# A change to a kernel

A Trainium2 kernel in raw Bass. Each change is traced through the code before it is run; then its result is given, and at the end why.

## The inputs

From the reference program:

~~~python
D_MODEL = 1024
BATCH = 1
SEQ = 256
DEPTH = 2
GRID_W = 64
CTX_LEN = 256
HEAD_DIM = 64
ROPE_PAIRS_PER_AXIS = HEAD_DIM // 4
ROPE_THETA = 10000.0
EPS = 1e-6
Q_BLOCK = 128
NA_HEADS = 8
WIN_ROWS = 8
WIN_COLS = 16
GQA_HEADS = 8
GQA_KV_HEADS = 2
NA_W = NA_HEADS * HEAD_DIM
GQA_Q_W = GQA_HEADS * HEAD_DIM
GQA_KV_W = GQA_KV_HEADS * HEAD_DIM
AB_SPLITS = [NA_W, 2 * NA_W, 3 * NA_W, 3 * NA_W + GQA_Q_W, 3 * NA_W + GQA_Q_W + GQA_KV_W]
AB_IN = 3 * NA_W + GQA_Q_W + 2 * GQA_KV_W
AB_OUT = NA_W + GQA_Q_W
DIFF_HEADS = D_MODEL // (2 * HEAD_DIM)
DIFF_W = DIFF_HEADS * 2 * HEAD_DIM
DIFF_IN = 3 * DIFF_W
N_EXPERTS = 64
TOP_K = 8
D_EXPERT = D_MODEL // 4
ROUTED_SCALE = 2.5
MOE_BLOCK = 128
N_EVEN = (DEPTH + 1) // 2
N_ODD = DEPTH // 2
kernel_name = 'hybrid_na_gqa_diffattn_moe_dit'
_drawn_inputs = setup_inputs
def setup_inputs(seed: int = 0) -> dict:
    key = jax.random.key(seed)
    keys = jax.random.split(key, 29)
    D, E, F = D_MODEL, N_EXPERTS, D_EXPERT
    def normal(i, shape, scale):
        return jax.random.normal(keys[i], shape, jnp.float32) * scale
    def gain(i, shape):
        return 1.0 + normal(i, shape, 0.05)
    return {
        'x': normal(0, (BATCH, SEQ, D), 1.0),
        'c': normal(1, (BATCH, D), 1.0),
        'ctx': normal(2, (BATCH, CTX_LEN, D), 1.0),
        'c_ctx': normal(3, (D,), 1.0),
        'ada_w': normal(4, (DEPTH, D, 6 * D), 0.5 * D ** -0.5),
        'ada_b': normal(5, (DEPTH, 6 * D), 0.02),
        'norm_mix': gain(6, (DEPTH, D)),
        'norm_ffn': gain(7, (DEPTH, D)),
        'ab_w_in': normal(8, (N_EVEN, D, AB_IN), D ** -0.5),
        'ab_w_out': normal(9, (N_EVEN, AB_OUT, D), AB_OUT ** -0.5),
        'na_rpb': normal(10, (N_EVEN, NA_HEADS, 2 * WIN_ROWS - 1, 2 * WIN_COLS - 1), 0.05),
        'gqa_q_gain': gain(11, (N_EVEN, HEAD_DIM)),
        'gqa_k_gain': gain(12, (N_EVEN, HEAD_DIM)),
        'diff_w_in': normal(13, (N_ODD, D, DIFF_IN), D ** -0.5),
        'diff_w_out': normal(14, (N_ODD, DIFF_W, D), DIFF_W ** -0.5),
        'diff_lq1': normal(15, (N_ODD, HEAD_DIM), 0.1),
        'diff_lk1': normal(16, (N_ODD, HEAD_DIM), 0.1),
        'diff_lq2': normal(17, (N_ODD, HEAD_DIM), 0.1),
        'diff_lk2': normal(18, (N_ODD, HEAD_DIM), 0.1),
        'diff_sub_gain': gain(19, (N_ODD, 2 * HEAD_DIM)),
        'router_w': normal(20, (DEPTH, D, E), D ** -0.5),
        'router_bias': normal(21, (DEPTH, E), 0.01),
        'expert_w_gate': normal(22, (DEPTH, E, D, F), D ** -0.5),
        'expert_w_up': normal(23, (DEPTH, E, D, F), D ** -0.5),
        'expert_w_down': normal(24, (DEPTH, E, F, D), F ** -0.5),
        'shared_w_gate': normal(25, (DEPTH, D, F), D ** -0.5),
        'shared_w_up': normal(26, (DEPTH, D, F), D ** -0.5),
        'shared_w_down': normal(27, (DEPTH, F, D), F ** -0.5),
        'final_norm': gain(28, (D,)),
    }
def setup_inputs(seed=0):
    import zlib
    import numpy as np
    out = dict(_drawn_inputs(seed))
    spreads = {}
    factors = {'na_rpb': 8.0,
     'gqa_q_gain': 5.254,
     'gqa_k_gain': 6.732,
     'diff_lk1': 2.781,
     'diff_lk2': 3.674,
     'diff_sub_gain': 3.006}
    for name, (base, spread) in spreads.items():
        noise = np.random.default_rng([zlib.crc32(name.encode()), seed]).standard_normal(out[name].shape)
        drawn = base * np.exp(spread * noise) if base else spread * noise
        out[name] = jnp.asarray(drawn.astype(out[name].dtype))
    for name, factor in factors.items():
        out[name] = (out[name] * factor).astype(out[name].dtype)
    return out
~~~

## The kernel

This version passes the check below. Parts that the changes do not touch are left out, as marked.

~~~python
from contextlib import ExitStack
import numpy as np
import concourse.bass as bass
from concourse import mybir
F32 = mybir.dt.float32
BF16 = mybir.dt.bfloat16
I32 = mybir.dt.int32
ALU = mybir.AluOpType
ACT = mybir.ActivationFunctionType
AX = mybir.AxisListType.X
P = 128
D = 1024
KD = D // P
CTX = 256
LAT = 256
# ... lines 16 to 23 left out
DIFF_HEADS = 8
# ... lines 25 to 32 left out
STREAMS = 2
TILES = (CTX + LAT) // P
# ... lines 35 to 42 left out
for _name, _n in (("ident", P), ("pick", 2), ("flip", P), ("before", P), ("ones", P), ("iota", 512), ("fours", P // 4),
                  ("na_mask", GRID_W), ("cos", 2 * ROPE), ("sin", 2 * ROPE), ("tok_hi", TILES),
# ... lines 45 to 55 left out
BATCH = 4
class Plan:
    def __init__(self, caps, rings, groups):
# ... lines 59 to 73 left out
        self.at = {rank: q for q, rank in enumerate(self.seq)}
# ... lines 75 to 78 left out
    def tiles(self, n):
# ... lines 80 to 82 left out
        if len(set(ranks)) == 1:
            return [(self.at[ranks[0]], 0, SLOTS)]
        if ranks[0] == ranks[1] and ranks[2] == ranks[3]:
            return [(self.at[ranks[0]], 0, 2 * UNIT), (self.at[ranks[2]], 2 * UNIT, 2 * UNIT)]
        return [(self.at[rank], UNIT * i, UNIT) for i, rank in enumerate(ranks)]
# ... lines 88 to 99 left out
    def places(self):
        places, at = {}, 0
        for name, row in self.table().items():
            places[name] = (at, at + len(row))
            at += len(row)
        places["key_col"] = (at, at + 1)
        places["fold"] = (at + 1, at + 1 + E)
        return places, at + 1 + E
# ... lines 108 to 138 left out
def constants():
# ... lines 140 to 169 left out
    put("tok_hi", np.tile(P * np.arange(TILES) - BIG, (P, 1)))
# ... lines 171 to 176 left out
        self.core, self.nc, self.name, self.sems = core, core.nc, name, []
# ... lines 178 to 207 left out
BLOCK = 512
STREAM = 4
AB_FIRST = 3
class Stream:
# ... lines 212 to 227 left out
    def feed(self, sp, upto, first, used=None):
        for n in range(self.fed, upto):
            if n - STREAM >= first:
                sp.wait_ge(*used(n - STREAM - first))
            src = self.blocks[n]
            sp.dma_start(self.at(n)[:, :, 0:src.shape[-1]], src).then_inc(self.loaded[n % STREAM], 16)
        self.fed = max(self.fed, upto)
    def at(self, n):
        return self.wb[:, n % STREAM, :].rearrange("p (k n) -> p k n", n=BLOCK)
    def take(self, pe, n):
        pe.wait_ge(self.loaded[n % STREAM], 16 * (n // STREAM + 1))
        return self.at(n)
class Core:
    def __init__(self, nc, ctx, a):
# ... lines 242 to 245 left out
        self.x = sb("x_res", [P, TILES, D])
# ... lines 247 to 249 left out
        self.amp = sb("amp", [P, 2, 2, STREAMS, KD])
        self.hT = sb("hT", [P, KD, TILES * P])
# ... lines 252 to 254 left out
        self.stream = Stream(nc, self.wb, a)
        self.ps = ctx.enter_context(nc.psum_tensor("ps", [P, 8, 512], F32))
# ... lines 257 to 262 left out
    def gate_column(self, layer, which, stream, k):
        return self.mod[:, layer, (2 + 3 * which) * KD + k, stream:stream + 1]
    def shift_column(self, layer, which, stream, k):
        return self.mod[:, layer, 3 * which * KD + k, stream:stream + 1]
class Modulation:
    def __init__(self, core, st, jobs, first, sum_banks, col_banks):
        self.core, self.jobs, self.first = core, jobs, first
# ... lines 270 to 275 left out
    def pe_sums(self, pe, n):
        core, nc = self.core, self.core.nc
        w = core.stream.take(pe, self.first + n)
        if n >= len(self.sum_banks):
            pe.wait_ge(self.part_ready, n - len(self.sum_banks) + 1)
        bank = self.sum_banks[n % len(self.sum_banks)]
        for k in range(KD):
            g = 32 * (k % 4)
            mm = nc.tensor.matmul(core.ps[g:g + 32, bank, :], core.silu[:, k, :], w[:, k, :], start=k < 4,
                                  stop=k >= 4, skip_group_check=True, tile_position=(0, g))
        mm.then_inc(self.sums_ready, 1)
    def pe_columns(self, pe, n):
        core, nc = self.core, self.core.nc
# ... lines 289 to 291 left out
        bank = self.col_banks[n % len(self.col_banks)]
        for j in range(4):
            mm = nc.tensor.matmul(core.ps[:, bank, 2 * j:2 * j + 2], self.part[:, n % 2, j * P:(j + 1) * P],
                                  core.c("pick"), start=True, stop=True)
        mm.then_inc(self.colsum_ready, 1)
    def dve_part(self, dve, n):
# ... lines 298 to 300 left out
        bank = self.sum_banks[n % len(self.sum_banks)]
        self.core.nc.vector.tensor_copy(self.part[:, n % 2, :], self.core.ps[:, bank, :]).then_inc(self.part_ready, 1)
# ... lines 303 to 312 left out
    def dve_finish_layer(self, link, layer):
        core, nc = self.core, self.core.nc
        per = BLOCK // P
        mine = [b for l, b in self.jobs if l == layer]
        lo, hi = per * min(mine), per * (max(mine) + 1)
        for s in range(STREAMS):
            m = core.mod[:, layer, lo:hi, s]
            link(nc.vector.tensor_tensor(m, m, core.cols[:, 6 * KD * layer + lo:6 * KD * layer + hi], ALU.add))
        for which in range(2):
            at = (3 * which + 1) * KD
            if not lo <= at < hi:
                continue
            gain = core.cols[:, 12 * KD + 16 * which + KD * layer:][:, 0:KD]
            for s in range(STREAMS):
                link(nc.vector.scalar_tensor_tensor(out=core.amp[:, layer, which, s, :],
                                                    in0=core.mod[:, layer, at:at + KD, s], scalar=1.0,
                                                    in1=gain, op0=ALU.add, op1=ALU.mult))
PARTS = 4
class LateModulation(Modulation):
    def __init__(self, core, st, jobs, first, bank, rows):
        self.core, self.jobs, self.first, self.bank = core, jobs, first, bank
# ... lines 334 to 342 left out
    def pe_sums(self, pe, n):
        core, nc = self.core, self.core.nc
        w = core.stream.take(pe, self.first + n)
# ... lines 346 to 350 left out
        for k in range(KD):
            g = 32 * (k % 4)
            mm = nc.tensor.matmul(core.ps[g:g + 32, self.bank, :], core.silu[:, k, :], w[:, k, :], start=k < 4,
                                  stop=k >= 4, skip_group_check=True, tile_position=(0, g))
        mm.then_inc(self.sums_ready, 1)
    def dve_part(self, dve, n):
# ... lines 357 to 359 left out
        self.core.nc.vector.tensor_copy(self.part[n % PARTS], self.core.ps[:, self.bank, :]).then_inc(self.part_ready, 1)
    def act_rows(self, act, n):
        layer, _ = self.jobs[n]
        at = 8 * self.of[layer].index(n)
        act.wait_ge(self.part_ready, n + 1)
        for s in range(STREAMS):
            act.dma_start(self.rows[layer][at + 4 * s:at + 4 * s + 4, :],
                          self.part[n % PARTS][s:s + 97:32, :]).then_inc(self.rows_in[n % PARTS], 16)
    def pe_turn(self, pe, layer):
        core, nc = self.core, self.core.nc
# ... lines 370 to 374 left out
        for j in range(4):
            mm = nc.tensor.matmul(core.ps[:, self.bank, 2 * blocks * j:2 * blocks * (j + 1)],
# ... lines 377 to 379 left out
    def dve_layer(self, dve, layer, link):
        at, blocks = self.layers.index(layer), len(self.of[layer])
        dve.wait_ge(self.layer_turned, at + 1)
        first = self.jobs[self.of[layer][0]][1]
        out = self.core.mod[:, layer, 4 * first:4 * (first + blocks), :].rearrange("p (n j) s -> p j n s", j=4)
        turned = self.core.ps[:, self.bank, 0:8 * blocks].rearrange("p (j n s) -> p j n s", j=4, s=STREAMS)
        for j in range(4):
            ins = self.core.nc.vector.tensor_copy(out[:, j], turned[:, j])
        ins.then_inc(self.layer_taken, 1)
        dve.wait_ge(self.layer_taken, at + 1)
        self.dve_finish_layer(link, layer)
class RowNorm:
    def __init__(self, core, st, tiles):
        self.core, self.tiles = core, tiles
        self.ss, self.rs = st.sb("ss", [P, TILES]), st.sb("rs", [P, 3, TILES])
        self.sq_ready, self.var_ready, self.root_ready = st.sem("sq"), st.sem("var"), st.sem("root")
        self.row_ready, self.inverse = st.sem("row"), st.sem("inverse")
    def act_square(self, act, i):
        self.core.nc.scalar.activation(self.core.xn[:, i, :], self.core.x[:, self.tiles[i], :], ACT.Square,
                                       accum_out=self.ss[:, i:i + 1]).then_inc(self.sq_ready, 1)
    def act_root(self, act, i):
        act.wait_ge(self.var_ready, i + 1)
        self.core.nc.scalar.activation(self.rs[:, 1, i:i + 1], self.rs[:, 0, i:i + 1],
                                       ACT.Sqrt).then_inc(self.root_ready, 1)
    def dve_rows(self, dve, i):
        nc, rs = self.core.nc, self.rs
        dve.wait_ge(self.sq_ready, i + 1)
        nc.vector.tensor_scalar(rs[:, 0, i:i + 1], self.ss[:, i:i + 1], 1.0 / D, EPS, ALU.mult,
                                ALU.add).then_inc(self.var_ready, 1)
        dve.wait_ge(self.root_ready, i + 1)
        nc.vector.reciprocal(rs[:, 2, i:i + 1], rs[:, 1, i:i + 1]).then_inc(self.inverse, 1)
        dve.wait_ge(self.inverse, i + 1)
        nc.vector.tensor_scalar(self.core.xn[:, i, :], self.core.x[:, self.tiles[i], :], rs[:, 2, i:i + 1], None,
                                ALU.mult).then_inc(self.row_ready, 1)
MOD_BLOCKS = 6 * D // BLOCK
MOD_FIRST = 2 * D // BLOCK
def modulation(core, a):
    nc = core.nc
    with Stage(core, "adaln") as st:
        rows = st.sb("rows", [P, P])
        hT = core.hT[:].rearrange("p k (s c) -> p k s c", s=STREAMS)
        early = CONST["pick"][1]
        items = [(s, k) for s in range(STREAMS) for k in range(KD)]
        on_act = lambda n: n % 8 in (2, 5, 7)
        turned, taken = st.sem("turned"), [st.sem("taken_dve"), st.sem("taken_act")]
        mod_ready, late_in = st.sem("mod_ready"), st.sem("late_in")
        cond = st.sb("cond", [P, STREAMS, KD])
        tmp = st.sb("tmp", [P, 2, STREAMS * KD])
        const_in, rows_in, cond_in = (st.sem(n) for n in ("const_in", "rows_in", "cond_in"))
# ... lines 429 to 447 stand in the diff
                sp.dma_start(rows[nb:nb + 16, :], a["norm_mix"].rearrange("l (j p) -> (l j) p", p=P)).then_inc(rows_in, 16)
                sp.dma_start(rows[nb + 16:nb + 32, :], a["norm_ffn"].rearrange("l (j p) -> (l j) p", p=P)).then_inc(rows_in, 16)
                core.stream.feed(sp, MOD_FIRST, 0, m.used)
                sp.dma_start(core.const[:, early:], a["consts"][:, early:CONST_W]).then_inc(late_in, 16)
                core.stream.feed(sp, MOD_FIRST + STREAM, 0, m.used)
                sp.wait_ge(late_in, 16)
            @block.scalar
            def _(act):
                act.wait_ge(cond_in, 32)
                nc.scalar.activation(tmp[:, 0, :], cond[:].rearrange("p s k -> p (s k)"), ACT.Exp,
                                     scale=-1.0).then_inc(e_ready, 1)
                for i in range(TILES):
# ... lines 460 to 509 stand in the diff
                link(nc.vector.reciprocal(tmp[:, 0, :], tmp[:, 1, :]))
                nc.vector.tensor_tensor(core.silu[:, :, 0:STREAMS].rearrange("p k s -> p s k"), cond[:],
                                        tmp[:, 0, :].rearrange("p (s k) -> p s k", s=STREAMS),
# ... lines 513 to 536 stand in the diff
    heads = pairs.shape[1]
    even, odd = pairs[:, :, :, 0], pairs[:, :, :, 1]
    t = [tmp[:, i, 0:heads * ROPE].rearrange("p (h r) -> p h r", h=heads) for i in range(4)]
    c = cos.rearrange("p (o r) -> p o r", o=1).to_broadcast([P, heads, ROPE])
    s = sin.rearrange("p (o r) -> p o r", o=1).to_broadcast([P, heads, ROPE])
    nc.vector.tensor_tensor(t[0], even, c, ALU.mult)
    nc.vector.tensor_tensor(t[1], odd, s, ALU.mult)
    nc.vector.tensor_tensor(t[2], even, s, ALU.mult)
    link(nc.vector.tensor_tensor(t[3], odd, c, ALU.mult))
    nc.vector.tensor_tensor(even, t[0], t[1], ALU.subtract)
    link(nc.vector.tensor_tensor(odd, t[2], t[3], ALU.add))
class QKNorm:
    ITEMS = [("q", c) for c in range(4)] + [("k", g) for g in range(GQA_KV)]
    def __init__(self, core, st, a, w):
        self.core, self.a, self.w = core, a, w
        self.gain = st.sb("gain", [P, 2, HEAD])
        self.sq = st.sb("sq", [P, TILES, GQA_HEADS * HEAD])
        self.ss = st.sb("ss", [P, 4, TILES * GQA_HEADS])
        self.sk = st.sb("sk", [P, 4, TILES * GQA_KV])
        self.tmp = st.sb("tmp", [P, 4, GQA_HEADS * ROPE])
        self.kdup = st.sb("kdup", [P, TILES, GQA_KV, 2, HEAD])
        self.gains_in, self.own = st.sem("gains_in"), st.sem("own")
        self.var_ready, self.root_ready = st.sem("var_ready"), st.sem("root_ready")
        self.qk_ready, self.turned = st.sem("qk_ready"), st.sem("turned")
        self.taken = [st.sem("taken_dve"), st.sem("taken_act")]
# ... lines 562 to 572 left out
    def act_take(self, act):
        for n in range(1, len(self.ITEMS), 2):
            act.wait_ge(self.turned, n + 1)
            self.core.nc.scalar.copy(*self.place(n)).then_inc(self.taken[1], 1)
    def dve_take(self, dve):
        for n in range(0, len(self.ITEMS), 2):
            dve.wait_ge(self.turned, n + 1)
            self.core.nc.vector.tensor_copy(*self.place(n)).then_inc(self.taken[0], 1)
    def dve_norm(self, dve):
        core, nc = self.core, self.core.nc
# ... lines 583 to 590 left out
        link(nc.vector.tensor_reduce(sk[:, 0, :].rearrange("p (t g) -> p t g", t=TILES),
# ... lines 592 to 599 left out
        for t in range(TILES):
# ... lines 601 to 613 left out
            if t < TILES - 1:
                link(ins)
        ins.then_inc(self.qk_ready, 1)
    def pe_turn(self, pe):
        nc = self.core.nc
        pe.wait_ge(self.qk_ready, 1)
        for n, (kind, c) in enumerate(self.ITEMS):
            for t in range(TILES):
# ... lines 622 to 624 left out
            mm.then_inc(self.turned, 1)
def project_even(core, a, w):
# ... lines 627 to 629 left out
    first = core.stream.start["ab_w_in"]
    with Stage(core, "proj0") as st:
        pad = st.sb("rpb_pad", [NA_HEADS * rows, P])
        rpb_sem, rpb_ready = st.pool_sem("rpb_sem"), st.sem("rpb_ready")
        summed, taken = st.sem("summed"), st.sem("taken")
        blocks = [3, 4, 0, 1, 2]
        items = [(b, j) for b in blocks for j in range(4)]
# ... lines 637 to 641 left out
        with nc.Block() as block:
            @block.sync
            def _(sp):
                qk.load(sp)
                core.stream.feed(sp, core.stream.end["ab_w_in_rest"] + STREAM, first, lambda b: (summed, 4 * b + 4))
# ... lines 647 to 666 left out
            def _(pe):
                for n, (b, j) in enumerate(items):
                    wb = core.stream.take(pe, first + blocks.index(b))
                    if n >= 8:
                        pe.wait_ge(taken, n - 7)
                    for k in range(KD):
                        if b < 2:
                            lhs, rhs = wb[:, k, j * P:(j + 1) * P], core.hT[:, k, :]
                        else:
                            lhs, rhs = core.hT[:, k, j * P:(j + 1) * P], wb[:, k, 0:widths[b]]
# ... lines 677 to 679 left out
                pe.wait_ge(taken, len(items))
                qk.pe_turn(pe)
            @block.vector
            def _(dve):
                dve.wait_ge(taken, 8)
# ... lines 685 to 687 left out
            def _(act):
                for n, (b, j) in enumerate(items):
# ... lines 690 to 692 left out
                    nc.scalar.activation(target(b, j), core.ps[:, n % 8, 0:widths[b]], ACT.Copy,
                                         scale=SCALE if b == 0 else 1.0).then_inc(taken, 1)
                qk.act_take(act)
def attend_even(core, w):
    nc = core.nc
    with Stage(core, "attn0") as st:
        p = st.sb("p", [P, 4, 512])
        pn = st.sb("pn", [P, 4, 512])
        pT = st.sb("pT", [P, 4, 4, CTX])
# ... lines 702 to 705 left out
        turned, pT_ready, summed, out_done = st.sem("turned"), st.sem("pT_ready"), st.sem("summed"), st.sem("out_done")
        own, rest_own = st.sem("own"), st.sem("rest_own")
        items = [(2 * c + e, s, i) for c in range(HEADS // 2) for s in range(STREAMS) for i in range(2) for e in range(2)]
        pairs = len(items) // 2
        rest = LateModulation(core, st, [(0, b) for b in range(MOD_FIRST, MOD_BLOCKS)] + [(1, b) for b in range(MOD_BLOCKS)],
                              core.stream.start["ada_rest"], 7, core.pool[:, 3, :])
# ... lines 712 to 714 left out
        turn_at = {m: [l for l in rest.layers if rest.of[l][-1] in sums_at.get(m - 3, [])] for m in range(pairs + 4)}
# ... lines 716 to 720 left out
        def keys(s):
            return CTX if s == 0 else CTX + LAT
# ... lines 723 to 733 left out
        with nc.Block() as block:
            @block.sync
            def _(sp):
                core.stream.feed(sp, core.stream.end["ab_w_out"], rest.first, rest.used)
                st.clear_left(sp)
            @block.tensor
            def _(pe):
                def score(m):
# ... lines 742 to 754 left out
                    for e in range(2):
                        h = items[2 * m + e][0]
                        if h < NA_HEADS and s == 1:
                            bias = w.bias[:, h, 2 - 2 * i:2 - 2 * i + NA_ROWS, :].rearrange("p u c -> p (u c)")
                            nc.tensor.matmul(core.ps[:, 2 * (m % 2) + e, CTX:CTX + LAT], core.c("flip"), bias, start=False,
                                             stop=True, skip_group_check=True).then_inc(scored, 1)
                def turn(n):
                    wait_normed(pe, n)
                    if n >= 2:
                        pe.wait_ge(pT_ready, n - 1)
                    for kt in range(keys(items[n][1]) // P):
                        mm = nc.tensor.transpose(core.ps[:, 4 + n % 2, kt * P:(kt + 1) * P],
                                                 pn[:, n % 4, kt * P:(kt + 1) * P], core.c("ident"))
                    mm.then_inc(turned, 1)
                def weigh(g):
# ... lines 770 to 773 left out
                    for kt in range(keys(s) // P):
                        for e in range(2):
                            h = items[4 * g + e][0]
                            mm = nc.tensor.matmul(core.ps[HEAD * e:HEAD * (e + 1), 6, 0:CTX],
# ... lines 778 to 781 left out
                for m in range(pairs + 4):
                    if m < pairs:
                        score(m)
                    for l in turn_at[m]:
# ... lines 786 to 788 left out
                    if 2 <= m < pairs + 2:
                        turn(2 * m - 4)
                        turn(2 * m - 3)
# ... lines 792 to 794 left out
            def _(dve):
                def take_max(n):
# ... lines 797 to 799 left out
                    bank = 2 * (n // 2 % 2) + n % 2
                    nc.vector.tensor_reduce(mx[:, n % 4, 0:1], core.ps[:, bank, 0:keys(items[n][1])], AX,
# ... lines 802 to 808 left out
                def take_turned(n):
                    nk = keys(items[n][1])
                    g, i, e = n // 4, n // 2 % 2, n % 2
                    dve.wait_ge(turned, n + 1)
# ... lines 813 to 818 left out
                for m in range(pairs + 2):
# ... lines 820 to 822 left out
                    for l in turn_at[m]:
# ... lines 824 to 832 left out
            def _(act):
                def take_out(g):
                    c, s = items[4 * g][0] // 2, items[4 * g][1]
                    act.wait_ge(summed, g + 1)
                    nc.scalar.copy(core.hT[:, c, s * CTX:(s + 1) * CTX],
                                   core.ps[:, 6, 0:CTX]).then_inc(out_done, 1)
                def exp(n):
                    nk = keys(items[n][1])
                    bank = 2 * (n // 2 % 2) + n % 2
                    act.wait_ge(max_ready, n + 1)
                    nc.scalar.activation(p[:, n % 4, 0:nk], core.ps[:, bank, 0:nk], ACT.Exp, bias=mx[:, n % 4, 1:2],
                                         accum_out=mx[:, n % 4, 2:3]).then_inc(exp_ready, 1)
                def scale(n):
                    nk = keys(items[n][1])
                    act.wait_ge(recip_ready, n + 1)
                    if n >= 4:
                        act.wait_ge(turned, n - 3)
# ... lines 850 to 865 left out
            def _(pool):
                for n in (n for n in range(len(items)) if n % 3 != 2):
                    nk = keys(items[n][1])
                    pool.wait_ge(recip_ready, n + 1)
                    if n >= 4:
                        pool.wait_ge(turned, n - 3)
                    nc.gpsimd.tensor_scalar(pn[:, n % 4, 0:nk], p[:, n % 4, 0:nk], mx[:, n % 4, 3:4], None,
                                            ALU.mult).then_inc(norm_pool, 1)
def project_out(core, layer, which_w, tiles, oT_at, ffn_gate, sw):
# ... lines 875 to 877 left out
    with Stage(core, f"out{layer}") as st:
# ... lines 879 to 887 left out
        turned, h_dve, h_act = st.sem("turned"), st.sem("h_dve"), st.sem("h_act")
        paired, pair_taken, logits = st.sem("paired"), st.sem("pair_taken"), st.sem("logits")
        first = core.stream.start[which_w]
        items = [(t, half) for t in tiles for half in range(2)]
        norm = RowNorm(core, st, tiles)
        turn_bank = lambda i: 4 + 2 * (i % 2)
        ffn_bank = lambda i: 0 if i == len(streams) - 1 else 6
        def h_part(i, k):
            t = tiles[i]
            return (core.hT[:, k, t * P:(t + 1) * P],
                    core.ps[:, turn_bank(i) + k // 4, (k % 4) * P:(k % 4 + 1) * P],
                    core.amp[:, layer, 1, t // 2, k:k + 1], core.shift_column(layer, 1, t // 2, k))
        with nc.Block() as block:
# ... lines 901 to 905 left out
            def _(pe):
# ... lines 907 to 915 left out
                def turn(i):
                    pe.wait_ge(norm.row_ready, i + 1)
                    if i == 1:
                        pe.wait_ge(gates_ready, len(streams))
                        pe.wait_ge(ffn_taken, len(streams) - 1)
                    if i >= 2:
                        pe.wait_ge(h_dve, i - 1)
                        pe.wait_ge(h_act, i - 1)
                    for k in range(KD):
                        mm = nc.tensor.transpose(core.ps[:, turn_bank(i) + k // 4, (k % 4) * P:(k % 4 + 1) * P],
                                                 core.xn[:, i, k * P:(k + 1) * P], core.c("ident"))
                        if k % 4 == 3:
                            mm.then_inc(turned, 1)
# ... lines 929 to 939 left out
                def pair_of(i):
# ... lines 941 to 947 left out
                    for k in range(KD):
                        g = E * (k % 2)
                        mm = nc.tensor.matmul(core.ps[g:g + E, 2, (i % 2) * P:(i % 2 + 1) * P], sw.rw[:, k, :],
                                              core.hT[:, k, t * P:(t + 1) * P], start=k < 2, stop=k >= KD - 2,
# ... lines 952 to 959 left out
                for n, (t, half) in enumerate(items):
                    wo = core.stream.take(pe, first + half)
                    if n >= 2:
                        pe.wait_ge(added, n - 1)
                    for k in range(KD):
                        mm = nc.tensor.matmul(core.ps[:, n % 2, :], core.hT[:, k, oT_at(t)], wo[:, k, :],
# ... lines 966 to 969 left out
                    if half == 1 and n >= 3:
                        turn(n // 2 - 1)
# ... lines 972 to 985 left out
                turn(NT - 1)
# ... lines 987 to 990 left out
            def _(dve):
                def take_h(i):
                    dve.wait_ge(turned, 2 * i + 1)
                    for k in range(4):
                        out, src, amp, shift = h_part(i, k)
                        ins = nc.vector.tensor_scalar(out, src, amp, shift, ALU.mult, ALU.add)
# ... lines 997 to 1012 left out
                for n, (t, half) in enumerate(items):
# ... lines 1014 to 1027 left out
                    if n >= 2:
                        if half == 0:
                            norm.dve_rows(dve, n // 2 - 1)
# ... lines 1031 to 1036 left out
                norm.dve_rows(dve, NT - 1)
# ... lines 1038 to 1041 left out
            def _(act):
                def take_h(i):
                    act.wait_ge(turned, 2 * i + 2)
                    for k in range(4, KD):
                        out, src, amp, shift = h_part(i, k)
                        ins = nc.scalar.activation(out, src, ACT.Identity, scale=amp, bias=shift)
                    ins.then_inc(h_act, 1)
                def take_ffn(i):
                    act.wait_ge(ffn_spread, i + 1)
                    nc.scalar.copy(ffn_gate[:, i, :].rearrange("p (h c) -> p h c", h=2),
                                   core.ps[:, ffn_bank(i):ffn_bank(i) + 2, :]).then_inc(ffn_taken, 1)
                for i in range(NT):
                    act.wait_ge(added, 2 * i + 2)
                    norm.act_square(act, i)
                    norm.act_root(act, i)
# ... lines 1057 to 1065 left out
class EvenBuffers:
    def __init__(self, core, stack):
# ... lines 1068 to 1071 left out
        self.kvb = sb("kvb", [P, TILES, 2 * GQA_KV * HEAD])
# ... lines 1073 to 1129 left out
def feed_forward(core, r, sw, final_norm):
# ... lines 1131 to 1140 left out
    with Stage(core, f"ffn{layer}") as st:
        def scratch(piece, at, *shape):
            n = int(np.prod(shape))
            flat = core.pool[:, piece, at:at + n]
# ... lines 1145 to 1180 left out
        if last:
# ... lines 1182 to 1184 left out
            norm = RowNorm(core, st, tiles)
# ... lines 1186 to 1193 left out
        wd = [core.pool[:, 0, :], core.pool[:, 1, :], core.hT[:, 0:4, :].rearrange("p k t -> p (k t)"),
              core.hT[:, 4:8, :].rearrange("p k t -> p (k t)"), sw.wd[:].rearrange("p k d -> p (k d)")]
# ... lines 1196 to 1201 left out
        turned, taken, rows_out = st.sem("turned"), st.sem("taken"), st.sem("rows_out")
# ... lines 1203 to 1232 left out
        def h(k, i):
            return core.hT[:, k, (t0 + i) * P:(t0 + i + 1) * P]
        def pe_shared_gate_up(pe, i, lo=0, hi=KD):
            if i >= 2:
                pe.wait_ge(sh_hid, i - 1)
            for k in range(lo, hi):
                mm = nc.tensor.matmul(core.ps[:, i % 2, :], h(k, i), sw.wgu[:, k].rearrange("p g f -> p (g f)"),
                                      start=k == 0, stop=k == KD - 1)
            if hi == KD:
# ... lines 1242 to 1253 left out
        def pe_shared_turn(pe, i):
            pe.wait_ge(sh_hid, i + 1)
            if i == 0:
                pe.wait_ge(taken, 2 * NT)
# ... lines 1258 to 1268 left out
        def pe_shared_down(pe, i):
# ... lines 1270 to 1278 left out
            bank = sh_bank(i)
            for half in range(2):
                for k in range(KF):
                    mm = nc.tensor.matmul(core.ps[:, bank + half, :], hidT[:, i % 2, k, :],
                                          sw.wd[:, k, half * 512:(half + 1) * 512], start=k == 0, stop=k == KF - 1)
            mm.then_inc(sh_down, 1)
        def dve_shared_add(dve, i):
# ... lines 1286 to 1290 left out
            bank = sh_bank(i)
            grow = r.ffn_gate[:, r.streams.index(t // 2), :].rearrange("p (h c) -> p h c", h=2)
            nc.vector.tensor_tensor(y[:, i % 2, :].rearrange("p (h c) -> p h c", h=2), core.ps[:, bank:bank + 2, :], grow,
# ... lines 1294 to 1296 left out
        def wd_at(s, half, k):
            at = k * D + half * 512
            return wd[s][:, at:at + 512]
# ... lines 1300 to 1340 left out
        def pe_info(pe, b):
# ... lines 1342 to 1344 left out
            for m, n in enumerate(plan.batch_rounds(b)):
                for i in range(NT):
                    at = info_at + 18 * m
# ... lines 1348 to 1351 left out
        def dve_info(dve, b, link):
            m = len(plan.batch_rounds(b))
            lo, hi = b * BATCH, b * BATCH + m
# ... lines 1355 to 1484 left out
        def dve_final(dve, i):
            rs = norm.rs
            dve.wait_ge(norm.sq_ready, i + 1)
            nc.vector.tensor_scalar(rs[:, 0, i:i + 1], norm.ss[:, i:i + 1], 1.0 / D, EPS, ALU.mult,
                                    ALU.add).then_inc(norm.var_ready, 1)
            dve.wait_ge(norm.root_ready, i + 1)
            nc.vector.reciprocal(rs[:, 2, i:i + 1], rs[:, 1, i:i + 1]).then_inc(norm.inverse, 1)
            dve.wait_ge(norm.inverse, i + 1)
# ... lines 1493 to 1617 left out
        with nc.Block() as block:
# ... lines 1619 to 1663 left out
            def _(act):
                act.wait_ge(vg_turned, 1)
                nc.scalar.copy(vgT[:], core.ps[:, 6, 0:NT * P]).then_inc(vgT_ready, 1)
# ... lines 1667 to 1671 left out
                for n, (i, half) in enumerate(back):
                    act.wait_ge(turned, n + 1)
                    nc.scalar.copy(hrow[:, i, half * 512:(half + 1) * 512],
                                   core.ps[:, back_bank(n), :]).then_inc(taken, 1)
                    if half == 1:
                        act.wait_ge(taken, n + 1)
# ... lines 1678 to 1839 left out
            def _(pe):
# ... lines 1841 to 1870 left out
                for n, (i, half) in enumerate(back):
                    if n >= 2:
                        pe.wait_ge(taken, n - 1)
# ... lines 1874 to 1876 left out
                    mm.then_inc(turned, 1)
                pe.wait_ge(taken, 2 * NT - 1)
# ... lines 1879 to 1923 left out
def combine_project(core, r, w):
# ... lines 1925 to 1929 left out
    with Stage(core, "mix1") as st:
# ... lines 1931 to 1936 left out
        sq_ready, var_ready, root_ready, row_ready = (st.sem(n) for n in ("sq", "var", "root", "row"))
        turned, h_dve, h_act = st.sem("turned"), st.sem("h_dve"), st.sem("h_act")
        summed, kv_taken, q_taken = st.sem("summed"), st.sem("kv_taken"), st.sem("q_taken")
        y_view = r.y_rows.rearrange("(t p k) d -> t p k d", p=P, k=TOP_K)
        items = [(t, b) for t in range(TILES) for b in range(kv)] + [(t, kv + b) for t in (2, 3) for b in range(2)]
# ... lines 1942 to 1947 left out
        with nc.Block() as block:
# ... lines 1949 to 1968 left out
            def _(pe):
                def turn(t):
                    pe.wait_ge(row_ready, t + 1)
                    if t >= 1:
                        pe.wait_ge(h_dve, t)
                        pe.wait_ge(h_act, t)
                    for k in range(KD):
                        mm = nc.tensor.transpose(core.ps[:, 6 + k // 4, (k % 4) * P:(k % 4 + 1) * P],
                                                 xn[:, t, k * P:(k + 1) * P], core.c("ident"))
                        if k % 4 == 3:
                            mm.then_inc(turned, 1)
# ... lines 1980 to 1994 left out
            def _(dve):
                link = Chain(dve, own)
                for t in range(TILES):
# ... lines 1998 to 2022 left out
                    nc.vector.tensor_scalar(xn[:, t, :], core.x[:, t, :], rs[:, 2, t:t + 1], None,
                                            ALU.mult).then_inc(row_ready, 1)
                    dve.wait_ge(turned, 2 * t + 1)
                    for k in range(4):
                        out, src, amp, shift = h_part(t, k)
# ... lines 2028 to 2037 left out
                for n in range(kv * TILES, len(items)):
# ... lines 2039 to 2042 left out
                    if b == kv + 1:
                        dve.wait_ge(q_taken, n - kv * TILES + 1)
                        turn_pairs(w.q[:, t - 2, :], t)
            @block.scalar
            def _(act):
# ... lines 2048 to 2053 left out
                def take_h(t):
                    act.wait_ge(turned, 2 * t + 2)
                    for k in range(4, KD):
                        out, src, amp, shift = h_part(t, k)
# ... lines 2058 to 2062 left out
                for t in range(TILES):
                    for b in range(kv):
# ... lines 2065 to 2071 left out
                        nc.scalar.copy(out, core.ps[:, n % 6, :]).then_inc(kv_taken, 1)
def turn_odd(core, a, w):
    nc = core.nc
    with Stage(core, "turn1") as st:
# ... lines 2076 to 2079 left out
        turned, taken = st.sem("turned"), [st.sem("taken_dve"), st.sem("taken_act")]
        items = [("k", c, 0) for c in range(KD)] + [("k", c, 1) for c in range(KD)] + [("q", c, 1) for c in range(KD)]
        def target(kind, c, s):
            return w.kT[:, c, s * CTX:(s + 1) * CTX] if kind == "k" else w.qT[:, c, :]
        with nc.Block() as block:
# ... lines 2085 to 2091 left out
            def _(pe):
                for n, (kind, c, s) in enumerate(items):
                    if n >= 8:
                        pe.wait_ge(taken[n % 2], (n - 8) // 2 + 1)
# ... lines 2096 to 2099 left out
                    mm.then_inc(turned, 1)
            @block.scalar
            def _(act):
                for n in range(1, len(items), 2):
                    act.wait_ge(turned, n + 1)
                    nc.scalar.copy(target(*items[n]), core.ps[:, n % 8, 0:CTX]).then_inc(taken[1], 1)
# ... lines 2106 to 2108 left out
            def _(dve):
                link = Chain(dve, own)
                def take(n):
                    dve.wait_ge(turned, n + 1)
                    nc.vector.tensor_copy(target(*items[n]), core.ps[:, n % 8, 0:CTX]).then_inc(taken[0], 1)
# ... lines 2114 to 2124 left out
def attend_odd(core, w):
    nc = core.nc
    KEYS = CTX + LAT
    with Stage(core, "attn1") as st:
# ... lines 2129 to 2140 left out
        items = [(h, t) for h in range(DIFF_HEADS) for t in range(2)]
        N = len(items)
        with nc.Block() as block:
# ... lines 2144 to 2147 left out
            def _(pe):
# ... lines 2149 to 2157 left out
                def turn(n):
                    pe.wait_ge(mixed, n + 1)
                    if n >= 2:
                        pe.wait_ge(pT_ready, n - 1)
                    for kt in range(4):
                        mm = nc.tensor.transpose(core.ps[:, 2 + n % 2, kt * P:(kt + 1) * P],
                                                 pd[:, n % 2, kt * P:(kt + 1) * P], core.c("ident"))
                    mm.then_inc(turned, 1)
# ... lines 2166 to 2182 left out
            def _(act):
# ... lines 2184 to 2191 left out
                def take_turned(n):
                    act.wait_ge(turned, n + 1)
                    if n >= 2:
                        act.wait_ge(summed, n - 1)
                    nc.scalar.copy(pT[:, n % 2].rearrange("p k q -> p (k q)"), core.ps[:, 2 + n % 2, :]).then_inc(pT_ready, 1)
                def square_out(n):
# ... lines 2198 to 2201 left out
                    at = DIFF_HEADS * t + h
                    nc.scalar.activation(sq[:, n % 2, :], w.o[:, t, h, :], ACT.Square,
                                         accum_out=w.o_sq[:, at:at + 1]).then_inc(o_squared, 1)
# ... lines 2205 to 2218 left out
            def _(dve):
# ... lines 2220 to 2229 left out
                def mix(n):
                    dve.wait_ge(scaled, n + 1)
                    if n >= 2:
                        dve.wait_ge(turned, n - 1)
# ... lines 2234 to 2248 left out
def norm_heads(core, w):
    nc = core.nc
    H = DIFF_HEADS
    with Stage(core, "subnorm") as st:
        sq = st.sb("sq", [P, 2 * H, 2 * HEAD])
        rs = st.sb("rs", [P, 4, 2 * H])
        own, var_ready, root_ready, o_ready, turned, taken = (
            st.sem(n) for n in ("own", "var_ready", "root_ready", "o_ready", "turned", "taken"))
        o = w.o[:].rearrange("p t h d -> p (t h) d")
        with nc.Block() as block:
# ... lines 2259 to 2262 left out
            def _(dve):
# ... lines 2264 to 2273 left out
                for n in range(4):
                    dve.wait_ge(turned, n + 1)
                    t, half = n // 2, n % 2
                    nc.vector.tensor_copy(core.hT[:, 4 * half:4 * half + 4, t * P:(t + 1) * P],
                                          core.ps[:, n, :].rearrange("p (h q) -> p h q", q=P)).then_inc(taken, 1)
# ... lines 2279 to 2283 left out
            def _(pe):
                for n in range(4):
# ... lines 2286 to 2288 left out
                    mm.then_inc(turned, 1)
# ... lines 2290 to 2310 left out
        core = Core(nc, ctx, a)
# ... lines 2312 to 2346 left out
~~~

## The check

Each version is built for the chip and then run in the instruction-level simulator with its race detector on. The run must end, and the outputs must be finite and agree with the reference within bounds. A version can fail by a data race, a semaphore race, a deadlock, NaN or inf, wrong values, a read of memory that it has not written, or a refusal by the build. The simulator fills memory that was never written with NaN and refuses most reads of bytes that still belong to an earlier tile. The race detector takes semaphore waits and drains, with what follows from them, as order. Queue order serves between TensorE's matmuls and transposes, except in the row-tile case below; on another engine it does not order a compute instruction's write after an earlier compute instruction's read, whatever the distance. It also counts as data races, when nothing orders them, two engines on one PSUM bank and 32-partition quadrant, reads included; two matmuls from different row tiles of one tiling mode into one bank and quadrant; and two Pool instructions in which different Q7 cores both read or both write the same 16 partitions, the cores being counted from each operand's start partition. A wait on an engine's compute instruction covers its earlier compute instructions. Most reads of SBUF or PSUM bytes last written under another tensor's name are refused, padding included.

## Change 1, to the kernel above

~~~diff
--- before.py
+++ after.py
@@ -429,19 +429,26 @@
         x_in = [st.sem(f"x_in{s}") for s in range(STREAMS)]
         norm = RowNorm(core, st, list(range(TILES)))
         e_ready, silu_ready, rowsT, own = (st.sem(n) for n in ("e_ready", "silu_ready", "rowsT", "own"))
-        m = Modulation(core, st, [(0, b) for b in range(MOD_FIRST)], 0, [0, 1, 2, 3], [4])
+        m = Modulation(core, st, [(0, b) for b in range(MOD_FIRST)], 0, [0, 1], [4])
+        def raw(n):
+            s, k = items[n]
+            return hT[:, k, s, :]
+        def turn_at(n):
+            s, k = items[n]
+            bank, at = (k % 4, 0) if s == 0 else (k // 2, k % 2 * CTX)
+            return core.ps[:, (2, 3, 6, 7)[bank], at:at + CTX]
         def modulated(n):
             s, k = items[n]
-            return hT[:, k, s, :], hT[:, k, s, :], core.amp[:, 0, 0, s, k:k + 1], core.shift_column(0, 0, s, k)
+            return raw(n), raw(n) if s == 0 else turn_at(n), core.amp[:, 0, 0, s, k:k + 1], core.shift_column(0, 0, s, k)
         with nc.Block() as block:
             @block.sync
             def _(sp):
                 sp.dma_start(cond[:, 0, :], a["c_ctx"].rearrange("(p k) -> p k", k=KD)).then_inc(cond_in, 16)
                 sp.dma_start(cond[:, 1, :], a["c"].rearrange("o (p k) -> (o p) k", k=KD)).then_inc(cond_in, 16)
                 sp.dma_start(core.const[:, 0:early], a["consts"][:, 0:early]).then_inc(const_in, 16)
-                core.stream.feed(sp, 1, 0)
+                core.stream.feed(sp, 2, 0)
                 sp.dma_start(core.x[:, 0:2], a["ctx"].rearrange("o (t p) d -> p (o t) d", p=P)).then_inc(x_in[0], 16)
-                core.stream.feed(sp, 2, 0)
+                core.stream.feed(sp, 3, 0)
                 sp.dma_start(core.x[:, 2:4], a["x"].rearrange("o (t p) d -> p (o t) d", p=P)).then_inc(x_in[1], 16)
                 nb = 2 * 6 * KD
                 sp.dma_start(rows[0:nb, :], a["ada_b"].rearrange("l (j p) -> (l j) p", p=P)).then_inc(rows_in, 16)
@@ -460,50 +467,50 @@
                     act.wait_ge(x_in[i // 2], 16)
                     norm.act_square(act, i)
                     norm.act_root(act, i)
-                    if i % 2 == 1:
-                        for n in range(4 * i - 3, 4 * i + 4, 2):
+                    if i == 1:
+                        for n in range(1, KD, 2):
                             act.wait_ge(turned, n + 1)
-                            s, k = items[n]
-                            nc.scalar.copy(hT[:, k, s, :], core.ps[:, 6 + n % 2, 0:CTX]).then_inc(taken[1], 1)
+                            nc.scalar.copy(raw(n), turn_at(n)).then_inc(taken[1], 1)
                 act.wait_ge(mod_ready, 1)
-                act.wait_ge(taken[0], len(items) // 2)
-                act.wait_ge(taken[1], len(items) // 2)
+                act.wait_ge(taken[0], KD // 2)
+                act.wait_ge(taken[1], KD // 2)
                 for n in range(len(items)):
                     if on_act(n):
+                        act.wait_ge(turned, n + 1)
                         out, src, amp, shift = modulated(n)
                         nc.scalar.activation(out, src, ACT.Identity, scale=amp, bias=shift)
             @block.tensor
             def _(pe):
-                def turn(s):
-                    pe.wait_ge(norm.row_ready, 2 * s + 2)
-                    for n in range(KD * s, KD * s + KD):
-                        if n >= 2:
-                            pe.wait_ge(taken[n % 2], n // 2)
-                        k = items[n][1]
+                def turn(lo, hi):
+                    for n in range(lo, hi):
+                        s, k = items[n]
+                        if s == 0 and n >= 4:
+                            pe.wait_ge(taken[n % 2], n // 2 - 1)
                         for j in range(2):
-                            mm = nc.tensor.transpose(core.ps[:, 6 + n % 2, j * P:(j + 1) * P],
+                            mm = nc.tensor.transpose(turn_at(n)[:, j * P:(j + 1) * P],
                                                      core.xn[:, 2 * s + j, k * P:(k + 1) * P], core.c("ident"))
                         mm.then_inc(turned, 1)
                 pe.wait_ge(silu_ready, 1)
                 pe.wait_ge(const_in, 16)
                 for n in range(MOD_FIRST):
                     m.pe_sums(pe, n)
-                    if n == 0:
-                        turn(0)
+                    if n == 1:
+                        pe.wait_ge(norm.row_ready, 2)
+                        turn(0, KD)
+                    if n == 3:
+                        pe.wait_ge(norm.row_ready, TILES)
+                        for e in range(2):
+                            pe.wait_ge(taken[e], KD // 2)
+                        turn(KD, KD + 4)
                     m.pe_columns(pe, n)
-                    if n == 1:
-                        turn(1)
+                    if n == 3:
+                        turn(KD + 4, 2 * KD)
                     if n == 2:
                         pe.wait_ge(rows_in, 48)
                         nc.tensor.transpose(core.ps[:, 5, 0:P], rows[:], core.c("ident")).then_inc(rowsT, 1)
             @block.vector
             def _(dve):
                 link = Chain(dve, own)
-                def take(s):
-                    for n in range(KD * s, KD * s + KD, 2):
-                        dve.wait_ge(turned, n + 1)
-                        k = items[n][1]
-                        nc.vector.tensor_copy(hT[:, k, s, :], core.ps[:, 6 + n % 2, 0:CTX]).then_inc(taken[0], 1)
                 link(nc.vector.memset(core.silu[:], 0.0))
                 dve.wait_ge(e_ready, 1)
                 link(nc.vector.tensor_scalar(tmp[:, 1, :], tmp[:, 0, :], 1.0, None, ALU.add))
@@ -513,24 +520,25 @@
                                         ALU.mult).then_inc(silu_ready, 1)
                 for n in range(MOD_FIRST):
                     m.dve_part(dve, n)
-                    if n == 0:
+                    if n == 1:
                         norm.dve_rows(dve, 0)
                         norm.dve_rows(dve, 1)
-                        take(0)
+                        for j in range(0, KD, 2):
+                            dve.wait_ge(turned, j + 1)
+                            nc.vector.tensor_copy(raw(j), turn_at(j)).then_inc(taken[0], 1)
                     m.dve_take(dve, n)
-                    if n == 1:
+                    if n == 2:
                         norm.dve_rows(dve, 2)
                         norm.dve_rows(dve, 3)
-                        take(1)
-                    if n == 2:
                         dve.wait_ge(rowsT, 1)
                         link(nc.vector.tensor_copy(core.cols[:], core.ps[:, 5, 0:P]))
                 m.dve_finish(dve, link)
                 dve.sem_inc(mod_ready, 1)
-                dve.wait_ge(taken[0], len(items) // 2)
-                dve.wait_ge(taken[1], len(items) // 2)
+                dve.wait_ge(taken[0], KD // 2)
+                dve.wait_ge(taken[1], KD // 2)
                 for n in range(len(items)):
                     if not on_act(n):
+                        dve.wait_ge(turned, n + 1)
                         out, src, amp, shift = modulated(n)
                         nc.vector.tensor_scalar(out, src, amp, shift, ALU.mult, ALU.add)
 def rotate(nc, link, pairs, tmp, cos, sin):
~~~

### Trace

1. The diff in order.
- `m = Modulation(..., [0, 1], [4])`: sum banks go from four to two; column bank stays 4.
- New `raw(n)` and `turn_at(n)`: turned tiles go to PSUM banks 2, 3, 6, 7.
- `modulated(n)`: for stream 1 the source is now PSUM instead of `hT`.
- Sync queue: `feed` upto 2 and 3 instead of 1 and 2.
- Scalar: takes only items 1, 3, 5, 7, at i == 1; the final loop waits `taken` >= 4 each and `turned` >= n+1.
- Tensor: `turn(lo, hi)` at n == 1 (0..7), at n == 3 before the columns (8..11) and after them (12..15).
- Vector: takes items 0, 2, 4, 6 at n == 1; rows 2 and 3 at n == 2; the final loop waits `turned` per item.

2. Sum banks. `MOD_FIRST` is 4. `pe_sums` waits `part_ready` >= `n - len(self.sum_banks) + 1` from n = 2: block 2 needs 1, block 3 needs 2. `dve_part(n)` copies bank n % 2 and increments, so block 0's bank 0 has been read before block 2 writes it, and likewise bank 1. Banks 0 and 1 are disjoint from 2, 3, 6, 7 and from 4 and 5.

3. Stream feed. `feed` upto 2, then 3, then `MOD_FIRST` = 4 covers blocks 0..3 without meeting `n - STREAM >= first`. Blocks 4..7 then wait on `m.used`, as before. Slots are n % 4, so each first load has its own. `rows_in` still gets its three increments (48) before any feed that waits.

4. Stream 0 turning. Item n = k; banks run 2, 3, 6, 7, 2, 3, 6, 7. At n = 4 the wait is `taken[0]` >= 1, and the first vector take is item 0, bank 2. At n = 5, `taken[1]` >= 1 is item 1, bank 3. At n = 6, `taken[0]` >= 2 is item 2, bank 6. At n = 7, `taken[1]` >= 2 is item 3, bank 7. Could an engine still read a bank while TensorE writes it? Each bank holds one live item here, and its reader has incremented first. Closed.

5. Does anything deadlock around n = 1? TensorE issues sums(0), columns(0), sums(1), then waits `row_ready` >= 2. VectorE passes part(0), take(0), part(1), then rows 0 and 1, whose squares and roots ScalarE supplies at i = 0 and 1. Then takes 0, 2, 4, 6 on VectorE and 1, 3, 5, 7 on ScalarE feed the turning. At i = 1 ScalarE stays in its takes until `turned` is 8, which needs nothing from i = 2. No cycle.

6. Around n = 2 and 3. TensorE does sums(2), columns(2) and the transpose of `rows` into bank 5. VectorE does part(2), take(2), rows 2 and 3, then waits `rowsT`. TensorE reaches sums(3) with `part_ready` >= 2, then waits `row_ready` >= 4 and both `taken` >= 4. All of these are reached without help from n = 3. VectorE's part(3) needs sums(3), which TensorE issues before its waits for `row_ready` and `taken`. No deadlock here either.

7. Stream 1 placement. For k = 0..7, `(k // 2, k % 2 * CTX)` gives items 8, 9 to bank 2, items 10, 11 to bank 3, items 12, 13 to bank 6 and items 14, 15 to bank 7, at columns 0:256 and 256:512. Each bank is 512 fp32 columns, so nothing runs out of bounds. The preceding waits `taken[e]` >= 4 mean that every stream 0 read is over before item 8 writes. Transposes write disjoint columns and nothing accumulates, so the halves keep their values.

8. Who reads stream 1? `on_act = lambda n: n % 8 in (2, 5, 7)` gives ScalarE items 10, 13, 15, and VectorE items 8, 9, 11, 12, 14. Bank 2 has VectorE alone. Bank 3 has ScalarE on item 10 and VectorE on item 11. Bank 6 has VectorE on 12 and ScalarE on 13. Bank 7 has VectorE on 14 and ScalarE on 15. All these cover 128 partitions, hence the same quadrants.

9. Is there an order between ScalarE's read of item 10 and VectorE's read of item 11? ScalarE waits `mod_ready` >= 1, `taken[0]` and `taken[1]` >= 4, and `turned` >= 11. VectorE gives `mod_ready` before its own final loop, then waits `taken` >= 4 and `turned` >= 12. The printed operations of the two final loops carry no `then_inc`, so neither engine can know that the other has finished. The Trainium skill's PSUM page says that two engines on one bank and quadrant collide even for two reads at disjoint columns. The check counts the same thing. The pair is unordered on every schedule, so the suspicion stands.

10. TensorE against the readers. Item 12's reader on VectorE waits `turned` >= 13, while TensorE goes straight on to item 13 in the same bank 6 with no wait on that read. The same holds for items 14 and 15 in bank 7. These are unordered write and read on one bank. For banks 2 and 3, `colsum_ready` for block 3 comes after `turn(KD, KD + 4)`; VectorE's take of that block, whose wait is in the left-out lines, would place items 8..11 ahead of the final loops.

11. Other new accesses. ScalarE and VectorE may both read PSUM, and the outputs go to SBUF as fp32 data. `hT` stream 0 is written as raw by one engine and rewritten by either after both `taken` >= 4. `hT` stream 1 is first written by the final loop, and its source is PSUM written by the transposes. `turned` has a single incrementing engine, so no semaphore race shows. `xn` rows 2 and 3 are covered by `row_ready` >= 4.

12. Weighing. Values, deadlock and space look sound. The certain fault is the unordered sharing of banks 3, 6 and 7 between ScalarE and VectorE in the final loops, with TensorE's writes of items 13 and 15 against reads of 12 and 14 beside it. The forecast is that the race detector reports a PSUM bank conflict in this first stage, ahead of anything else.

Verdict before the run: it fails with a data race (chance of passing: 4 in 100).

### Result

The version failed with a data race.

~~~text
PsumBankConflict: PSUM bank conflict (core 0): DVE READ(ps) and the earlier Activation READ(ps) both use PSUM bank 3, partitions 0-31, and nothing orders them: the earlier instruction is Activation instruction #17 and engine DVE is only synchronized with Activation instructions through #13.
Prior Instruction I-112 : ACT Activation wait:S[adaln_turned]>=11 out=[dt.float32@hT_set+1280:[[4096, 128], [1, 256]]] in=[dt.float32@ps_set+1536:[[4096, 128], [1, 256]], dt.float32@mod_set+5:[[192, 128], [1, 1]], dt.float32@amp_set+10:[[64, 128], [1, 1]], 0] func=ActivationFunctionType.Identity 
Current Instruction I-314 : DVE TensorScalarPtr wait:S[adaln_turned]>=12 out=[dt.float32@hT_set+1792:[[4096, 128], [1, 256]]] in=[dt.float32@ps_set+1792:[[4096, 128], [1, 256]], dt.float32@amp_set+11:[[64, 128], [1, 1]], dt.float32@mod_set+7:[[192, 128], [1, 1]]] op0=AluOpType.mult reverse0=False op1=AluOpType.add reverse1=False apply_transpose=False is_tensor_scalar_addr=False is_scalar_tensor_tensor=False is_tensor_tensor_scan=False negate_second_output=False 
~~~

## Trying a fix

Steps 9 and 10 found it. The message is bank 3: Activation #17 (I-112, `turned` >= 11) reads item 10, DVE I-314 (>= 12) item 11, DVE synchronized only through #13. A repair needs one reader per bank, and `turned` must cover the bank's second item.

~~~diff
--- before.py
+++ after.py
@@ -421,5 +421,5 @@
         early = CONST["pick"][1]
         items = [(s, k) for s in range(STREAMS) for k in range(KD)]
-        on_act = lambda n: n % 8 in (2, 5, 7)
+        on_act = lambda n: n % 8 in (2, 3, 6, 7)
         turned, taken = st.sem("turned"), [st.sem("taken_dve"), st.sem("taken_act")]
         mod_ready, late_in = st.sem("mod_ready"), st.sem("late_in")
@@ -477,5 +477,5 @@
                 for n in range(len(items)):
                     if on_act(n):
-                        act.wait_ge(turned, n + 1)
+                        act.wait_ge(turned, (n | 1) + 1)
                         out, src, amp, shift = modulated(n)
                         nc.scalar.activation(out, src, ACT.Identity, scale=amp, bias=shift)
@@ -539,5 +539,5 @@
                 for n in range(len(items)):
                     if not on_act(n):
-                        dve.wait_ge(turned, n + 1)
+                        dve.wait_ge(turned, (n | 1) + 1)
                         out, src, amp, shift = modulated(n)
                         nc.vector.tensor_scalar(out, src, amp, shift, ALU.mult, ALU.add)
~~~

ScalarE alone now reads banks 3 and 7 in the final loops, VectorE alone banks 2 and 6. Each read waits for both turns of its bank: 10, 12, 14 or 16, and `turned` ends at 16, reached without help from the final loops. Stream 0's new split is covered by both `taken` waits. The remaining risk is a left-out wait, or the order at the end of the block, where the final reads now touch PSUM; both look likely sound. Chance of passing: 88 in 100.

The patched version passed the check.

The pass confirms one reader per stream 1 bank together with the wider `turned` waits; neither part was run alone, and the patched version was not run on a chip. The fault is cured. One reader per bank is not the only repair, as the try had it: a wait that orders the two engines' reads of a bank would also serve, and so would, in banks 6 and 7, a TensorE wait for the first item's read in place of the wider `turned` wait. Given up are the overlap of reading item 12 or 14 with turning 13 or 15, and the old share: ScalarE modulates 8 items instead of 6, with stream 0's items 3, 5 and 6 changing engine though they needed no change.

## Why change 1 failed

The deciding rule is in the Trainium skill's PSUM page: two engines on one bank and quadrant conflict, even read against read at disjoint columns.

In the kernel before the change, stream 1 was copied to `hT` and modulated there, so the final loops never touched PSUM.

A chip would be harmed too whenever the reads overlap: the page measured `PSUM_COLLISION`, status 1004 and mostly wrong data for colliding ScalarE and VectorE reads.

The trace in hindsight. The forecast was right. Step 9 decided it, on the split of items by engine in step 8. Recounted and holding: `part_ready` thresholds 1 and 2, `taken` thresholds 1, 1, 2, 2, and ScalarE items 10, 13, 15. Banks 6 and 7 have the same reader conflict by the code (not run). Step 10's second fault follows from `turned` >= n + 1; the patched version waits for 14 and 16 instead, so it lacks that fault, which no run showed by itself. Step 10's ordering of banks 2 and 3 rested on a left-out wait. The failing version's deadlock and values stay unrun; the patched version, with the same placement in PSUM, passed on both.

To carry over. When a change moves an operand from SBUF to PSUM and packs several items in a bank, list for each bank and 32-partition quadrant every engine that reads or writes it, and require either one engine or a wait between them, reads included. A producer still filling the other half of the bank counts as well.
